# A change to a kernel

A Trainium2 kernel in raw Bass. Each change is traced through the code before it is run; then its result is given, and at the end why.

## The inputs

From the reference program:

~~~python
D_MODEL = 1024
BATCH = 1
SEQ = 512
DEPTH = 2
GRID_W = 64
MIX_WIDTH = 2 * D_MODEL
FOURIER_WIDTH = MIX_WIDTH // 2
N_FOURIER_GROUPS = 4
FOURIER_GROUP = FOURIER_WIDTH // N_FOURIER_GROUPS
ATTN_WIDTH = MIX_WIDTH - FOURIER_WIDTH
HEAD_DIM = 128
N_Q_HEADS = ATTN_WIDTH // HEAD_DIM
N_KV_HEADS = 2
Q_PER_KV = N_Q_HEADS // N_KV_HEADS
KV_WIDTH = N_KV_HEADS * HEAD_DIM
Q_BLOCK = 128
ROPE_THETA = 10000.0
ROPE_AXIS_DIM = HEAD_DIM // 2
RNN_WIDTH = MIX_WIDTH
N_RNN_BLOCKS = 16
RNN_BLOCK = RNN_WIDTH // N_RNN_BLOCKS
CONV_WIDTH = 4
CONV_LEFT = 2
RG_LRU_C = 8.0
NORM_EPS = 1e-6
EVEN_IN_WIDTH = 2 * FOURIER_WIDTH + ATTN_WIDTH + 2 * KV_WIDTH + ATTN_WIDTH
EVEN_SPLITS = (FOURIER_WIDTH,
               2 * FOURIER_WIDTH,
               2 * FOURIER_WIDTH + ATTN_WIDTH,
               2 * FOURIER_WIDTH + ATTN_WIDTH + KV_WIDTH,
               2 * FOURIER_WIDTH + ATTN_WIDTH + 2 * KV_WIDTH)
DEPTH_2 = 1
CHUNK = 64
EPS = 1e-6
GDN_HEADS = 8
GDN_DK = 128
def setup_inputs(seed=0):
    out = dict(first_inputs(seed))
    for name, value in second_inputs(seed + 1).items():
        if name != "x":
            out[name + "_2"] = value
    return out
def setup_inputs(seed=0):
    import zlib
    import numpy as np
    out = dict(_drawn_inputs(seed))
    spreads = {}
    factors = {'q_gain': 8.0,
     'k_gain': 4.675,
     'gate_a_b': 8.0,
     'gate_x_b': 5.785,
     'gdn_out_norm_w_2': 3.96,
     'hgrn_out_norm_w_2': 2.722,
     'norm_xattn_w_2': 5.196,
     'norm_mem_w_2': 5.15,
     'router_group_b_2': 64.0,
     'router_expert_b_2': 30.743,
     'final_norm_w_2': 7.628,
     'norm_ffn_w_2': 8.0}
    for name, (base, spread) in spreads.items():
        noise = np.random.default_rng([zlib.crc32(name.encode()), seed]).standard_normal(out[name].shape)
        drawn = base * np.exp(spread * noise) if base else spread * noise
        out[name] = jnp.asarray(drawn.astype(out[name].dtype))
    for name, factor in factors.items():
        out[name] = (out[name] * factor).astype(out[name].dtype)
    return out
~~~

## The kernel

This version passes the check below. Parts that the changes do not touch are left out, as marked.

~~~python
from contextlib import ExitStack
import numpy as np
import concourse.bass as bass
from concourse import mybir
F32 = mybir.dt.float32
F32R = mybir.dt.float32r
I32 = mybir.dt.int32
U32 = mybir.dt.uint32
ACT = mybir.ActivationFunctionType
ALU = mybir.AluOpType
AX = mybir.AxisListType
P = 128
# ... lines 13 to 15 left out
KD = D // P
# ... lines 17 to 44 left out
def constants():
# ... lines 46 to 53 left out
    def turn(k, s):
        return 2.0 * np.pi * ((s[:, None] * k[None, :]) % SEQ) / SEQ
    even, odd = np.arange(0, half + 1, 2), np.arange(1, half, 2)
    low, up = np.arange(quarter), np.arange(1, quarter + 1)
    out["c_dft_s"] = (np.concatenate([np.cos(turn(even, low)), np.cos(turn(odd, low)), -np.sin(turn(odd, up)),
                                      -np.sin(turn(even[1:-1], up))], 1) / np.sqrt(SEQ)).astype(np.float32)
    out["c_dft_q"] = (np.cos(turn(even, up[-1:])) / np.sqrt(SEQ)).astype(np.float32)
# ... lines 61 to 87 left out
def build(nc, io):
# ... lines 89 to 218 left out
    ident, m_before, ones, iota, m_le, m_gt, m_addT, m_addS = (masks[:, k] for k in range(8))
# ... lines 220 to 238 left out
    psum = [ctx.enter_context(nc.psum_tensor(f"bank{b}", [P, 512], F32)) for b in range(8)]
# ... lines 240 to 329 left out
    normed["mix"] = normed["final"]
# ... lines 331 to 353 left out
    XC = 6
# ... lines 355 to 373 left out
    gs = [[view(f"gs{e}_{k}", r, [P, 2, P], at=at + 1024 * k) for k in range(8)] for e, (r, at) in enumerate(g_at)]
# ... lines 375 to 431 left out
    both = early("both", [P, NT, NE])
    before = middle("before", [P, NT + 1, NE])
# ... lines 434 to 537 left out
    for name, tiles, features in (("even", NT, KD), ("odd", NT, KD), ("final", NT, 0), ("mix", NT, KD), ("mem", MEM // P, KD),
# ... lines 539 to 541 left out
    def at_row(name, t):
        if name == "final":
            return rows_at["final"] + 2 * t + 1
        if name == "mix":
            return rows_at["final"] + 2 * t + 2
        return rows_at[name] + t + 1
    def norm_bank(name, f):
        base = 4 * (pn[{"even": "f_in", "odd": "xr", "mix": "qkv2", "mem": "xk", "x": "xq"}[name]][0] % 2)
        if name == "mem":
            return psum[base + f // 2][:, (f % 2) * MEM:(f % 2) * MEM + MEM]
        return psum[(base + f) % 8][:]
# ... lines 553 to 563 left out
    def _(sp):
# ... lines 565 to 568 left out
        sp.dma_start(ident, io["c_masks"][0]).then_inc(sem("first_in"), 16)
# ... lines 570 to 636 left out
    def _(pool):
# ... lines 638 to 693 left out
        pool.wait_ge(sem("norm_lo"), feat_at["mix"] + KD)
# ... lines 695 to 745 left out
        pool.wait_ge(sem("y_T"), 2 * KD)
        load(resid[:], h_dram.rearrange("(t p) d -> p t d", p=P), "h_back")
        last = panels[pn["br_b"][-1]]
        pool.wait_ge(sem("panel_done"), last["done"] + last["nj"])
        load(mem_tok[:], io["mem_2"][0].rearrange("(t p) d -> p t d", p=P), "mem_in")
        together(pool, 21)
        load(x_gain[:], io["norm_ffn_w_2"].rearrange("a (h p k) -> p (a h) k", p=P, k=4), "router_in")
        pool.memset(w_router[:], 0.0).then_inc(sem("wr_clear"), 1)
        pool.wait_ge(*after("wr_clear", 1))
        load(w_router[:, :, 0:NG], io["router_group_w_2"][0].rearrange("(k p) n -> p k n", p=P), "router_in")
        load(w_router[:, :, NG:R], io["router_expert_w_2"][0].rearrange("(k p) n -> p k n", p=P), "router_in")
        load(b_router[:, 0:NG], io["router_group_b_2"].to_broadcast([P, NG]), "router_in")
        load(b_router[:, NG:], io["router_expert_b_2"].to_broadcast([P, NE]), "router_in")
        for t in range(NT):
            pool.wait_ge(sem("evac_dve"), panels[pn["xo"][1]]["evac_at"][t])
            load(hn_dram[t * P:t * P + P], resid[:, t], "hn_saved")
            if t == 0:
                load(hn_dram[SEQ:], resid[0:1, 0], "hn_saved")
        pool.memset(xg[:], 0.0).then_inc(sem("xg_clear"), 1)
        def gather(part, column):
            pool.indirect_dma_start(out=xg[part], out_offset=None, in_=hn_dram,
                                    in_offset=bass.IndirectOffsetOnAxis(ap=tok_of[part, column:column + 1], axis=0),
                                    bounds_check=SEQ, oob_is_err=False).then_inc(sem("x_rows"), 16)
        pool.wait_ge(sem("hn_saved"), 16 * (NT + 1))
        pool.wait_ge(sem("xg_clear"), 1)
        pool.wait_ge(sem("tok_there"), 1)
        gather(UP, 0)
        pool.wait_ge(sem("tok_there"), 3)
        pool.wait_ge(sem("x_T"), 1)
        gather(slice(0, P), PAIRS)
        for pair in range(1, PAIRS):
            pool.wait_ge(sem("x_T"), pair + 1)
            gather(slice(0, P), pair)
        pool.wait_ge(sem("gu_used"), 2 * NE)
        load(last_gain, io["final_norm_w_2"].rearrange("(a d) -> a d", a=1).to_broadcast([P, D]), "last_in")
        n_over = pool.value_load(over[0:1, OVER:OVER + 1], min_val=0, max_val=OVER)
        with pool.If(n_over > 0):
            for b in range(NE, BLOCKS):
                pool.wait_ge(sem("x_T"), b - NE + GATHERS)
                gather(UP, b)
    @block.tensor
    def _(pe):
        stage_n = [0]
        def stage(wait=True):
            stage_n[0] += 1
            if wait:
                together(pe, stage_n[0])
        def gemm_unit(p, ui, act_in, feature, ntok=SEQ, js=None):
            pan = panels[p]
            m = pan["units"][ui]
            last_unit = ui == len(pan["units"]) - 1
            if js is None:
                js = range(pan["nj"])
            if 0 in js:
                pe.wait_ge(sem("lo_done"), m + 1)
            wh, wl = split_to(m)
            for j in js:
                for k in range(4):
                    kk = 4 * ui + k
                    ah, al = act_in(kk)
                    first, last = kk == 0, last_unit and k == 3
                    c = slice(j * P, j * P + P)
                    if feature:
                        pairs = [(wh[:, k, c], ah), (wl[:, k, c], ah), (wh[:, k, c], al)]
                        out = psum[4 * (p % 2) + j][:, 0:ntok]
                    else:
                        pairs = [(ah[:, c], wh[:, k]), (ah[:, c], wl[:, k]), (al[:, c], wh[:, k])]
                        out = psum[4 * (p % 2) + j][:]
                    for x, (st, mv) in enumerate(pairs):
                        mm = pe.matmul(out, st, mv, start=first and x == 0, stop=last and x == 2)
                if last_unit:
                    mm.then_inc(sem("panel_done"), 1)
            if not last_unit and pan["nj"] - 1 in js:
                mm.then_inc(sem("unit_used"), 1)
        def banks_free(p):
# ... lines 821 to 826 stand in the diff
                for ui in range(len(panels[p]["units"])):
                    gemm_unit(p, ui, act_in, feature, ntok)
        def turn(name, t, fs):
            pe.wait_ge(sem("norm_rows"), at_row(name, t))
            for f in fs:
                tr = pe.transpose(norm_bank(name, f)[:, t * P:t * P + P], normed[name][:, t, f * P:f * P + P], ident)
                if t == NT - 1:
                    tr.then_inc(sem("norm_T"), 1)
        def norm(name, after_panels=None):
            if after_panels is None:
                for t in range(NT):
                    turn(name, t, range(KD))
                return
            for half, p in enumerate(after_panels):
                pe.wait_ge(sem("evac_dve"), panels[p]["at"] + panels[p]["nj"])
                for t in range(NT - 1):
                    turn(name, t, range(4 * half, 4 * half + 4))
            turn(name, NT - 1, range(KD))
        def hT(k):
            return hT_hi[:, k], hT_lo[:, k]
        def hT_as_it_comes(name):
            there = set()
            def f(k):
                if k not in there:
                    there.add(k)
                    pe.wait_ge(sem("norm_lo"), feat_at[name] + k + 1)
                return hT(k)
            return f
        stage()
        pe.wait_ge(sem("first_in"), 32)
        pe.transpose(psum[0][:, 0:KD], prow[0:KD, 0], ident[0:KD, 0:KD]).then_inc(sem("par_T"), 1)
        pe.wait_ge(sem("par_done"), 1)
        norm("even")
        gemm(pn["f_in"], hT_as_it_comes("even"), True)
        stage(wait=False)
        pe.wait_ge(sem("dft_in"), 16 * 6)
        RE, IM = slice(0, HC + 1), slice(HC + 1, GROUP)
        def channels(g):
            if g == 0:
                done = panels[pn["f_in"][0]]
                pe.wait_ge(sem("evac_act"), done["at"] + done["nj"])
            pe.wait_ge(sem("folded"), g + 1)
            at = 0
            for x, part in enumerate((RE, RE, IM, IM)):
                n = part.stop - part.start
                for k in range(2):
                    pe.matmul(psum[g][:, at:at + n], finT[:, 2 * g + k, x * P:x * P + P], dft_c[:, k, part], start=k == 0, stop=k == 1)
                at += n
        def quarter(g):
            if g:
                pe.wait_ge(sem("par_done"), g + 1)
            for k in range(2):
                mm = pe.matmul(psum[4 + g][0:1, RE], finT[:, 2 * g + k, SEQ - 1:SEQ], dft_c[:, k, RE], start=k == 0, stop=k == 1)
            mm.then_inc(sem("z_done"), 1)
        channels(0)
        done = panels[pn["f_in"][1]]
        pe.wait_ge(sem("evac_act"), done["at"] + done["nj"])
        pe.wait_ge(sem("par_in"), 16 * 12)
        for k, n in enumerate((104, 128, 104)):
            pe.transpose(psum[5 + k][:, 0:n], prow[0:n, k], ident[0:n, 0:n]).then_inc(sem("par_T"), 1)
        quarter(0)
        for g in range(1, GROUPS):
            channels(g)
            quarter(g)
        for i in range(KD):
            g, h = i // 2, i % 2
            n = min(i, GROUPS - 1)
            pe.wait_ge(sem("z_act"), (6, 12, 12, 18)[n])
            if n >= 2:
                pe.wait_ge(sem("z_dve"), 6)
            c = [0, HC + 1, GROUP + 1, GROUP + 1 + HC, SEQ]
            pe.matmul(psum[i][:, 0:HS + 1:2], z_re[:, g, h, 0], dft_s[:, c[0]:c[1]], start=True, stop=False)
            pe.matmul(psum[i][:, 0:HS + 1:2], z_q[:, g, h], dft_q[:], start=False, stop=True)
            pe.matmul(psum[i][:, 1:HS:2], z_re[:, g, h, 1], dft_s[:, c[1]:c[2]], start=True, stop=True)
            pe.matmul(psum[i][:, HS + 1:SEQ:2], z_im[:, g, h, 0], dft_s[:, c[2]:c[3]], start=True, stop=True)
            pe.matmul(psum[i][:, HS + 2:SEQ:2], z_im[0:P - 1, g, h, 1], dft_s[0:P - 1, c[3]:c[4]], start=True, stop=True).then_inc(sem("y_done"), 1)
        stage(wait=False)
# ... lines 904 to 917 left out
        stage(wait=False)
# ... lines 919 to 921 left out
        stage(wait=False)
        for t in range(NT):
            pe.wait_ge(sem("rope_done"), t + 1)
            for hg in range(3):
# ... lines 926 to 931 left out
                for h in range(4 * hg, min(4 * hg + 4, NQ + NKV)):
                    src = q_tok[:, t, h * HD:h * HD + HD] if h < NQ else kv_tok[:, t, (h - NQ) * HD:(h - NQ + 1) * HD]
                    tr = pe.transpose(qkT_bank(i)[:, (h % 4) * P:(h % 4) * P + P], src, ident)
                tr.then_inc(sem("qkT_done"), 1)
        stage(wait=False)
# ... lines 937 to 956 left out
        def mix(k):
# ... lines 958 to 965 left out
        for i in range(n_i):
# ... lines 967 to 973 left out
            for k in range(NT):
                tr = pe.transpose(psum[i % 2][:, k * P:k * P + P], probs[i % 4][:, k * P:k * P + P], ident)
            tr.then_inc(sem("at_tr"), 1)
            for j in {n_i - 3: (0, 1), n_i - 2: (2,), n_i - 1: (3,)}.get(i, ()):
                pe.wait_ge(sem("at_exp"), n_i - 3 + j)
                gemm_unit(pn["even_out"][0], 0, mix, False, js=(j,))
        attend(NQ - 2, NT - 1)
        for t in range(NT):
            attend(NQ - 1, t)
        stage(wait=False)
        for ui in range(1, 4):
            gemm_unit(pn["even_out"][0], ui, mix, False)
        gemm(pn["even_out"][1:2], mix, False)
        stage(wait=False)
        norm("odd", pn["even_out"])
        stage(wait=False)
        def tall(p, act_in):
            old = panels[p - 2]
            pe.wait_ge(sem("evac_act" if old["evac"] == "A" else "evac_dve"), old["at"] + old["nj"])
            m = panels[p]["units"][0]
            pe.wait_ge(sem("lo_done"), m + 1)
            wh, wl = split_to(m)
            for j in range(2):
                for k in range(KD):
                    ah, al = act_in(k)
                    c = (k % 2) * 256 + j * P
                    st_h, st_l = wh[:, k // 2, c:c + P], wl[:, k // 2, c:c + P]
                    for x, (st, mv) in enumerate(((st_h, ah), (st_l, ah), (st_h, al))):
                        mm = pe.matmul(tall_bank(p, j)[:], st, mv, start=k == 0 and x == 0, stop=k == KD - 1 and x == 2)
                mm.then_inc(sem("panel_done"), 1)
        def gates(blk):
            src = panels[pn["xr"][blk // 2]]
            pe.wait_ge(sem("evac_dve"), src["at"] + blk % 2 + 1)
            pe.wait_ge(sem(f"gates_in{blk % 2}"), 32 * (blk // 2 + 1))
            for d in range(2):
                for g in range(2):
                    n = 4 * blk + 2 * d + g
                    if n >= 4:
                        pe.wait_ge(sem("gate_sig"), n - 3)
                    pe.matmul(psum[n % 4][:], gate_w[blk % 2][:, g, d], xc[:, blk % XC], start=True, stop=True).then_inc(sem("gate_done"), 1)
        as_it_comes = hT_as_it_comes("odd")
        for s in range(4):
            for q in range(4):
                tall((pn["xr"], pn["r_gate"])[q // 2][2 * s + q % 2], as_it_comes if s == 0 and q == 0 else hT)
                if s or q >= 2:
                    gates(4 * s + q - 2)
        stage(wait=False)
        def rnn_unit(o, u, js=range(NT)):
            if u == 0:
                if o == 0:
                    last = panels[pn["r_gate"][-1]]
                    pe.wait_ge(sem("evac_act"), last["at"] + last["nj"])
                else:
                    pe.wait_ge(sem("gate_sig"), 4 * RB)
            pan = panels[pn["odd_out"][o]]
            m = pan["units"][u]
            if u:
                pe.wait_ge(sem("rp_lo"), u + NT)
            pe.wait_ge(sem("lo_done"), m + 1)
            wh, wl = split_to(m)
            for j in js:
                if u == 0:
                    pe.wait_ge(sem("rp_lo"), j + 1)
                c = slice(j * P, j * P + P)
                for k in range(4):
                    ah, al = rp_hi[:, 4 * u + k, c], rp_lo[:, 4 * u + k, c]
                    for x, (st, mv) in enumerate(((ah, wh[:, k]), (ah, wl[:, k]), (al, wh[:, k]))):
                        mm = pe.matmul(psum[4 * (pn["odd_out"][o] % 2) + j][:], st, mv, start=u == 0 and k == 0 and x == 0,
                                       stop=u == 3 and k == 3 and x == 2)
                if u == 3:
                    mm.then_inc(sem("panel_done"), 1)
            if u < 3:
                mm.then_inc(sem("unit_used"), 1)
        rnn_unit(0, 0)
        gates(14)
        rnn_unit(0, 1)
        gates(15)
        rnn_unit(0, 2)
        for u in range(3):
            rnn_unit(1, u)
        for x, j in SIDE_BY_SIDE:
            rnn_unit(x, 3, (j,))
        stage(wait=False)
        for j in (2, 3):
# ... lines 1058 to 1065 stand in the diff
                ah, al = hT(k)
                for x, (st, mv) in enumerate(((wab_hi[:, k], ah), (wab_lo[:, k], ah), (wab_hi[:, k], al))):
                    mm = pe.matmul(psum[0][0:2 * HEADS], st, mv, start=k == 0 and x == 0, stop=k == KD - 1 and x == 2)
            mm.then_inc(sem("ab_done"), 1)
        def decays_T():
            pe.wait_ge(sem("ab_act"), 1)
            for t in range(NT):
                tr = pe.transpose(psum[1][:, t * 16:t * 16 + 16], ab_rows[:, t * P:t * P + P], ident[0:16, 0:16])
            tr.then_inc(sem("ab_done"), 1)
        def sums_of_decays():
            pe.wait_ge(*after("g_log", 1))
            pe.matmul(psum[2][:, 0:32], m_le, col(GG, 32), start=True, stop=True)
            pe.matmul(psum[2][0:32, 128:256], col(GG, 32), m_le, start=True, stop=True).then_inc(sem("g_cum"), 1)
            pe.matmul(psum[3][:, 0:32], m_gt, col(GG, 32), start=True, stop=True).then_inc(sem("g_cum"), 1)
        def square_sums(a):
            pe.wait_ge(sem("ab_act"), a + 1)
            for f in range(HEADS):
                pe.wait_ge(*after("l2_sq", a * HEADS + f + 1))
                r, g = f // 4, QUARTERS[f % 4]
                mm = pe.matmul(psum[a][g], col(PICK + 1 - r, QW), sq[:, f], start=r == 0, stop=r == 1)
            mm.then_inc(sem("l2_ss"), 1)
        EE = range(4)
        def bank(e, b):
            return psum[2 * e + b]
        def two(e, b, at, f, inc=None):
            for c in range(2):
                mm = pe.matmul(bank(e, b)[:, at + c * P:at + c * P + P], *f(c), start=True, stop=True)
            if inc:
                mm.then_inc(sem(inc), 1)
        def blocks(e, b, at, f, inc=None):
            for c in range(2):
                for r in HALVES:
                    mm = pe.matmul(bank(e, b)[r, at + c * HF:at + c * HF + HF], *f(c, r), start=True, stop=True)
            if inc:
                mm.then_inc(sem(inc), 1)
        def two_T(e, b, at, f, inc=None):
            for c in range(2):
                mm = pe.transpose(bank(e, b)[:, at + c * P:at + c * P + P], f(c), ident)
            if inc:
                mm.then_inc(sem(inc), 1)
        def head(n, e):
            return (n + e) // 2
        def tile(n, f, e, c):
            t = 2 * (e % 2) + c
            return qkvT[:, f * HEADS + head(n, e), t * P:t * P + P]
        def grams(n, es):
            for e in es:
                two(e, 0, 256, lambda c: (tile(n, 1, e, c), tile(n, 1, e, c)), "g_gram")
        def query_products(n, es):
            for e in es:
                if n:
                    pe.wait_ge(sem("g_uw"), 2 * (n - 4 + e) + 2)
                two(e, 1, 256, lambda c: (tile(n, 1, e, c), tile(n, 0, e, c)), "g_qk")
        def others(n, es):
            for e in es:
                pe.wait_ge(sem("g_M"), 2 * (n + e) + 2)
                blocks(e, 0, 0, lambda c, r: (gs[e][2][r, c, r], ident[r, r]), "g_NT")
        def squares_of(n, es):
            for e in es:
                pe.wait_ge(sem("g_N16"), n + e + 1)
                pe.wait_ge(sem("g_M16"), n + e + 1)
                blocks(e, 0, 0, lambda c, r: (nm16[e][r, 1, c], nm16[e][r, 0, c]))
                blocks(e, 0, P, lambda c, r: (nm16[e][r, 0, c], nm16[e][r, 1, c]), "g_2pe")
        as_it_comes = hT_as_it_comes("mix")
        for n, p in enumerate(pn["qkv2"]):
            if n == 11:
                pe.wait_ge(*after("l2_mul", HEADS + 2))
                pe.wait_ge(sem("g_ready"), 1)
                grams(0, (0, 1))
                query_products(0, (0, 1))
            tall(p, as_it_comes if n == 0 else hT)
            if n == 2:
                decays()
            if n == 3:
                decays_T()
            if n == 5:
                sums_of_decays()
                square_sums(0)
            if n == 8:
                square_sums(1)
        stage(wait=False)
        others(0, (0, 1))
        last = panels[pn["qkv2"][-2]]
        pe.wait_ge(sem("evac_dve"), last["at"] + last["nj"])
        grams(0, (2,))
        query_products(0, (2,))
        last = panels[pn["qkv2"][-1]]
        pe.wait_ge(sem("evac_dve"), last["at"] + 1)
        grams(0, (3,))
        squares_of(0, (0, 1))
        others(0, (2, 3))
        squares_of(0, (2, 3))
        for n in range(0, 2 * HEADS, 4):
            if n:
                others(n, EE)
                squares_of(n, EE)
            for e in EE:
                pe.wait_ge(sem("g_2"), n + e + 1)
                blocks(e, 0, 0, lambda c, r: (nm2[e][r, 1, c], nm2[e][r, 0, c]))
                blocks(e, 0, P, lambda c, r: (nm2[e][r, 0, c], nm2[e][r, 1, c]), "g_4pe")
                if n == 0 and e == 3:
                    pe.wait_ge(sem("evac_dve"), last["at"] + last["nj"])
                    query_products(0, (3,))
                pe.wait_ge(sem("g_R1"), n + e + 1)
                blocks(e, 1, 0, lambda c, r: (nm2[e][r, 1, c], g_R[e][r, c]), "g_R2pe")
            for e in EE:
                pe.wait_ge(sem("g_4"), n + e + 1)
                pe.wait_ge(sem("g_R2"), n + e + 1)
                blocks(e, 0, P, lambda c, r: (nm16[e][r, 0, c], nm16[e][r, 1, c]))
                blocks(e, 0, 0, lambda c, r: (nm16[e][r, 1, c], g_R[e][r, c]), "g_R4pe")
            for e in EE:
                pe.wait_ge(sem("g_8"), n + e + 1)
                pe.wait_ge(sem("g_R4"), n + e + 1)
                blocks(e, 1, 0, lambda c, r: (nm2[e][r, 0, c], g_R[e][r, c]), "g_R8pe")
            if n == 0:
                pe.wait_ge(sem("silu2"), 3 * HEADS // 2 - 1)
                pe.wait_ge(*after("l2_mul", 2 * HEADS))
            if n == 12:
                pe.wait_ge(sem("silu2"), 3 * HEADS // 2)
            for e in EE:
                pe.wait_ge(sem("g_R8"), n + e + 1)
                two_T(e, 1, 0, lambda c: tile(n, 1, e, c))
                two_T(e, 1, 256, lambda c: tile(n, 2, e, c), "g_kvT")
            for lv in range(2):
                for e in EE:
                    pe.wait_ge(sem(("g_R8", "g_J0")[lv]), n + e + 1)
                    pe.wait_ge(sem(("g_M32", "g_M64")[lv]), n + e + 1)
                    blocks(e, 0, 0, lambda c, r: (g_R[e][r, c], ident[r, r]))
                    blocks(e, 0, P, lambda c, r: (below[e][r, lv, c], g_R[e][r, c]), f"g_TYpe{lv}")
                for e in EE:
                    pe.wait_ge(sem(f"g_TY{lv}"), n + e + 1)
                    if lv == 0:
                        pe.wait_ge(sem("g_kv"), n + e + 1)
                    blocks(e, 1, 0, lambda c, r: (nm2[e][r, 0, c], nm2[e][r, 1, c]), f"g_Jpe{lv}")
            for e in EE:
                pe.wait_ge(sem("g_J1"), n + e + 1)
                for c in range(2):
# ... lines 1203 to 1208 stand in the diff
                for c in range(2):
                    mm = pe.matmul(bank(e, 1)[UP, c * HF:c * HF + HF], nm2[e][UP, 0, c], nm2[e][UP, 1, c], start=True, stop=True)
                mm.then_inc(sem("g_Jpe2"), 1)
            if n + 4 < 2 * HEADS:
                grams(n + 4, EE)
            for e in EE:
                pe.wait_ge(sem("g_J2"), n + e + 1)
                pe.wait_ge(*after("g_Rd", 2 * (n + e) + 2))
                two(e, 1, 0, lambda c: (gs[e][7][:, c], g_vB[e][:, c]))
                two(e, 1, 256, lambda c: (g_kS[e][:, c], gs[e][7][:, c]), "g_uwpe")
# ... lines 1219 to 1224 stand in the diff
            if t:
                for h in range(HEADS):
                    if h % 4 == 0:
                        pe.wait_ge(*after("s_new", 2 * (t - 1) + h // 4 + 1))
                    mm = pe.matmul(psum[h // 4][:, (h % 4) * P:(h % 4) * P + P], qkvT[:, HEADS + h, ts], s_in[:, h],
                                   start=True, stop=True)
                    if h % 4 == 3:
                        mm.then_inc(sem("s_ws"), 1)
            for h in range(HEADS):
                if h % 4 == 0:
                    pe.wait_ge(*after("s_v", 2 * t + h // 4 + 1))
                    if t:
                        pe.wait_ge(*after("s_o", 2 * (t - 1) + h // 4 + 1))
                out = psum[2 + h // 4][:, (h % 4) * P:(h % 4) * P + P]
                if t:
                    pe.matmul(out, qkvT[:, h, ts], s_in[:, h], start=True, stop=False)
                mm = pe.matmul(out, intraT[:, h, t], vnew[:, h], start=t == 0, stop=True)
                if h % 4 == 3:
                    mm.then_inc(sem("s_ope"), 1)
            if t < NT - 1:
                for h in range(HEADS):
                    mm = pe.matmul(psum[4 + h // 4][:, (h % 4) * P:(h % 4) * P + P], qkvT[:, 2 * HEADS + h, ts], vnew[:, h],
                                   start=True, stop=True)
                    if h % 4 == 3:
                        mm.then_inc(sem("s_ds"), 1)
        def branch(b, w_panels):
            o = u_tok[:].rearrange("p t h d -> p t (h d)") if b == "a" else hintra[:].rearrange("p t h d -> p t (h d)")
            gate = pn["gate_" + b]
            gemm(gate[0:1], hT, True)
            for half in range(2):
                last = panels[(pn["og_" + b] + gate)[1 + half]]
                pe.wait_ge(sem("evac_act"), last["at"] + last["nj"])
                for t in range(NT):
                    pe.wait_ge(sem("y_rows"), t + 1 + (NT if b == "b" else 0))
                    for f in range(4):
                        c = (4 * half + f) * P
                        tr = pe.transpose(psum[4 * (gate[1 - half] % 2) + f][:, t * P:t * P + P], o[:, t, c:c + P], ident)
                        if t == NT - 1:
                            tr.then_inc(sem("y_T"), 1)
            pe.wait_ge(sem("y_lo"), 4 + (KD if b == "b" else 0))
            gemm(gate[1:2], hT, True)
            pe.wait_ge(sem("y_lo"), KD + (KD if b == "b" else 0))
            gemm(w_panels, lambda k: (y_hi[:, k], y_lo[:, k]), True)
        stage()
        pe.wait_ge(sem("hT_back"), 16)
        gemm(pn["og_a"], hT, False)
        branch("a", pn["br_a"])
        stage(wait=False)
        gemm(pn["f"], hT, True)
        gemm(pn["q"], hT, True)
        gemm(pn["i"], hT, False)
        last = panels[pn["i"][-1]]
        pe.wait_ge(sem("evac_act"), last["at"] + last["nj"])
        for h in range(HEADS):
            pe.wait_ge(*after("h_kd", h + 1))
            for t in range(NT):
                tr = pe.transpose(psum[h][:, t * P:t * P + P], forget[:, h, t * P:t * P + P], ident)
            tr.then_inc(sem("h_kdT"), 1)
        for h in range(HEADS):
            pe.wait_ge(*after("h_kdev", h + 1))
            for t in range(NT):
                for r in HALVES:
                    ts = slice(t * P + r.start, t * P + r.stop)
                    mm = pe.matmul(psum[h][r, t * HF:t * HF + HF], hexp[:, h, ts], hqT[:, h, ts], start=True, stop=True)
            mm.then_inc(sem("h_in"), 1)
        stage(wait=False)
        def chunk_sums(t):
            chunks = range(2 if t < NT - 1 else 1)
            for hg in range(2):
                if t:
                    pe.wait_ge(*after("hs_S", HEADS * (2 * t - 1) + 4 * hg + 4))
                else:
                    pe.wait_ge(*after("h_mask", 2 + hg + 1))
                for h in range(4 * hg, 4 * hg + 4):
                    for s in chunks:
# ... lines 1300 to 1331 left out
        stage(wait=False)
# ... lines 1333 to 1336 left out
        stage(wait=False)
# ... lines 1338 to 1342 left out
        stage(wait=False)
# ... lines 1344 to 1347 left out
        for t in range(MEM // P):
            pe.wait_ge(sem("norm_rows"), at_row("mem", t))
            for f in range(KD):
                tr = pe.transpose(norm_bank("mem", f)[:, t * P:t * P + P], mem_xs[:, t, f * P:f * P + P], ident)
# ... lines 1352 to 1359 left out
        for half in range(2):
            last = panels[pn["xv"][half]]
            pe.wait_ge(sem("evac_act"), last["at"] + last["nj"])
            for t in range(NT):
                turn("x", t, range(4 * half, 4 * half + 4))
# ... lines 1365 to 1375 left out
                               start=c == 0, stop=c == 1)
            mm.then_inc(sem("xa_sc"), 1)
        def xattend(h):
            pe.wait_ge(*after("xa_pT", NT * (h + 1)))
            if h:
                pe.wait_ge(*after("xa_lo", 2 * h))
            for c in range(2):
                for m in range(MEM // P):
                    mm = pe.matmul(psum[2 + c][:], xv[:, m, h * XD + c * P:h * XD + c * P + P], xpT[h % 2][:, m],
                                   start=m == 0, stop=m == MEM // P - 1)
                mm.then_inc(sem("xa_av"), 1)
        heads_there = set()
        def attended(k):
            if k not in heads_there:
                heads_there.add(k)
                pe.wait_ge(*after("xa_lo", k + 1))
            return xo_hi[:, k], xo_lo[:, k]
        last = panels[pn["xq"][0]]
        pe.wait_ge(sem("evac_act"), last["at"] + last["nj"])
        for i in range(3):
            xscores(i)
        gemm_unit(pn["xq"][1], 1, hT, True)
        stage(wait=False)
        for i in range(n_x):
            if i + 3 < n_x:
                xscores(i + 3)
            if i == 0:
                last = panels[pn["xq"][1]]
                pe.wait_ge(sem("evac_act"), last["at"] + last["nj"])
            pe.wait_ge(*after("xa_norm", i + 1))
            if i >= 2:
                pe.wait_ge(*after("xa_pT", i - 1))
            for m in range(MEM // P):
                tr = pe.transpose(psum[i % 2][:, m * P:m * P + P], xprobs[i % 4][:, m * P:m * P + P], ident)
            tr.then_inc(sem("xa_tr"), 1)
            if i % NT == 1 and i >= NT:
                xattend(i // NT - 1)
            for j in {n_x - 3: (0, 1), n_x - 2: (2,), n_x - 1: (3,)}.get(i, ()):
                pe.wait_ge(*after("xa_exp", n_x - 3 + j))
                gemm_unit(pn["xo"][0], 0, attended, False, js=(j,))
        xattend(XH - 1)
        stage(wait=False)
        gemm_unit(pn["xo"][0], 1, attended, False)
        banks_free(pn["xo"][1])
        gemm_unit(pn["xo"][1], 0, attended, False)
        turn_bank, out_bank = 4 * (pn["xo"][0] % 2), 4 * (pn["xo"][1] % 2)
        def turn_ffn(t, half):
            last = panels[pn["xo"][half]]
            pe.wait_ge(sem("evac_dve"), last["evac_at"][t if half else NT - 1])
            if half and t == 0:
                pe.wait_ge(*after("hnT_act", 2))
                pe.wait_ge(*after("hnT_dve", 2))
            for f in range(4 * half, 4 * half + 4):
                tr = pe.transpose(psum[turn_bank + f % 4][:, t * P:t * P + P], resid[:, t, f * P:f * P + P], ident)
                if t == NT - 1:
                    tr.then_inc(sem("hnT_pe"), 1)
        def keep_awake(n):
            for _ in range(n):
                pe.matmul(psum[7][:], ident, resid[:, 0, 0:512], start=True, stop=True)
        def logits_of(ks):
            for k in ks:
                pe.wait_ge(*after(("hnT_act", "hnT_dve")[k % 2], k // 2 + 1))
                mm = pe.matmul(psum[out_bank][HALVES[k % 2]], w_router[:, k], hnT[:, k], start=k < 2, stop=k >= KD - 2)
            return mm
        for t in range(NT):
            turn_ffn(t, 0)
        for t in range(NT):
            gemm_unit(pn["xo"][1], 1, attended, False, js=(t,))
            if t:
                turn_ffn(t - 1, 1)
        pe.wait_ge(*after("gain_folded", 1))
        logits_of(range(2))
        turn_ffn(NT - 1, 1)
        logits_of(range(2, KD)).then_inc(sem("rt_pe"), 1)
        pe.wait_ge(*after("rt_act", 1))
        for t in range(NT):
# ... lines 1452 to 1460 stand in the diff
                for half in HALVES:
# ... lines 1462 to 1467 stand in the diff
            for f in range(KD):
                rows = xg[UP, 512 * (f // 4) + f % 4:512 * (f // 4) + 512:4]
                tr = pe.transpose(psum[X_BANK][:, f * BLK:f * BLK + BLK], rows, ident[0:BLK, 0:BLK])
            tr.then_inc(sem("x_T"), 1)
        def pair_T(part, width):
            start = part.start
            for f in range(KD):
                rows = xg[part, 512 * (f // 4) + f % 4:512 * (f // 4) + 512:4]
                out = psum[PAIR_BANKS[f // 4]][:, (f % 4) * P + start:(f % 4) * P + start + width]
                tr = pe.transpose(out, rows, ident[part, part])
            tr.then_inc(sem("x_T"), 1)
        def gate_up(w, x, arrived):
            for f in range(KD):
                if f % 4 == 0:
                    arrived(f // 4)
                    arrived(2 + f // 4)
                for half, rows in enumerate(HALVES):
                    mm = pe.matmul(psum[GU_BANK][rows], x[:, f], w[2 * half + f // 4][:, f % 4], start=f == 0, stop=f == KD - 1)
                if f % 4 == 3:
                    mm.then_inc(sem("gu_used"), 1)
        def acts_T():
            for k in range(FF // P):
                tr = pe.transpose(psum[H_BANK][:, k * P:k * P + P], gu_rows[:, k], ident)
            tr.then_inc(sem("h_T"), 1)
        def down(w, arrived):
            for k in range(FF // P):
                if k % 2 == 0:
                    arrived(4 + k // 2)
                for half, rows in enumerate(HALVES):
                    mm = pe.matmul(psum[Y_BANK][rows], act_h[:, k], w[4 + k // 2][:, 2 * (k % 2) + half], start=k == 0, stop=k == FF // P - 1)
                if k % 2:
                    mm.then_inc(sem("d_used"), 1)
        def sums(y_parts, sel, t, banks, name=None, first=True, last=True):
            for part, y in enumerate(y_parts):
                for half, rows in enumerate(HALVES):
                    mm = pe.matmul(psum[banks[half]][:], sel[rows, t * P:t * P + P], y[rows],
                                   start=first and part == 0, stop=last and part == 1)
                    if part and name:
                        mm.then_inc(sem(name), 1)
        def of(e):
            return (ey_hi[e // (NE - 1)], ey_lo[e // (NE - 1)]), e_sel[e // (NE - 1)]
        def sum_rows(e, t):
            if t == 0:
                pe.wait_ge(sem("ey_lo"), e + 1)
            if e % 2 and t == 2:
                pe.wait_ge(sem("x_out"), e + 3)
            if banks_added(e, t) > 0:
                pe.wait_ge(sem("y_added"), banks_added(e, t))
            sums(*of(e), t, sum_banks(e, t), "y_sum")
        keep_awake(3)
        pe.wait_ge(sem("x_rows"), 16)
        pe.wait_ge(*after("rt_taken", 4))
        pair_T(UP, BLK)
        for e in range(NE):
            pe.wait_ge(sem("x_out"), e + 1)
            gate_up([piece(e, k) for k in range(PIECES)], xT[e % 2], lambda k: pe.wait_ge(*piece_in(e, k)))
            if e == 0:
                lists(6, over_r, over_list[:].rearrange("p n k b -> p n (k b)"))
            if e == NE - 1:
                pe.wait_ge(sem("ey_lo"), NE - 1)
                pe.wait_ge(sem("y_added"), 8 * PAIR)
                sums(*of(PAIR), 0, last_bank[0], last=False)
            elif e:
                sum_rows(e - 1, 0)
                sum_rows(e - 1, 1)
            if e == 0:
                pe.wait_ge(sem("x_rows"), 32)
                pair_T(LOW, BLK)
            elif e % 2 and e + 1 < NE:
                pe.wait_ge(sem("x_rows"), 16 * ((e + 1) // 2 + 2))
                pair_T(slice(0, P), P)
            pe.wait_ge(sem("gu_out"), e + 1)
            acts_T()
            if e == 0:
                keep_awake(1)
# ... lines 1543 to 1551 left out
        with pe.If(n_over > 0):
# ... lines 1553 to 1555 left out
            with pe.Fori(NE, BLOCKS) as b:
                pe.wait_ge(sem("x_out"), b)
                pe.wait_ge(sem("x_rows"), 16 * b + 16 * (GATHERS + 1 - NE))
                pe.matmul(psum[X_BANK][:, 0:BLK], xg[UP, 0:512:4], ident[0:BLK, 0:BLK], start=True, stop=True)
# ... lines 1560 to 1563 left out
                pe.matmul(psum[H_BANK][:, 0:P], gu_rows[:, 0], ident, start=True, stop=True)
# ... lines 1565 to 1574 left out
        def residual(t):
            for half in range(2):
                pe.matmul(psum[last_bank[t][half]][:], ident, resid[:, t, 512 * half:512 * half + 512], start=t == NT - 1, stop=False)
# ... lines 1578 to 1586 left out
    def _(act):
        stage_n = [0]
        next_hi = [0]
        def stage(wait=True):
# ... lines 1591 to 1621 left out
        def to(dst, func=ACT.Copy, **kw):
            return lambda x, j, bank: act.activation(dst(x, j), bank[:], func, **kw)
# ... lines 1624 to 1635 left out
        def norm_T(name, g, hi, nt=NT):
            for f in range(KD):
                act.wait_ge(sem("norm_T"), feat_at[name] + (f | 1 if name == "mem" else f) + 1)
                bank = norm_bank(name, f)
                act.activation(hi[:, f], bank, ACT.Copy, scale=pcol(g + f)).then_inc(sem("norm_hi"), 1)
# ... lines 1641 to 1651 left out
        stage(wait=False)
# ... lines 1653 to 1662 left out
        stage(wait=False)
# ... lines 1664 to 1672 left out
        def qkv_out(x, j, bank):
            for h in range(4 if x < 2 else NKV):
                n = j * (NQ + NKV) + 4 * x + h
                act.activation(squares[n // 32][:, n % 32], bank[:, h * HD:h * HD + HD], ACT.Square, accum_out=col(ST + n))
            return act.activation(q_tok[:, j, x * 512:x * 512 + 512] if x < 2 else kv_tok[:, j], bank[:], ACT.Copy)
# ... lines 1678 to 1681 left out
        stage(wait=False)
# ... lines 1683 to 1689 left out
        stage(wait=False)
# ... lines 1691 to 1719 left out
        stage(wait=False)
        norm_rows("odd", resid, added=pn["even_out"][-1])
        norm_T("odd", G_ODD, hT_hi)
        stage(wait=False)
# ... lines 1724 to 1791 left out
        stage(wait=False)
# ... lines 1793 to 1811 left out
        stage(wait=False)
        for t in range(NT):
# ... lines 1814 to 1816 left out
            act.activation(squared[(2 * t + 1) % 3][:], normed["mix"][:, t], ACT.Square, accum_out=col(T1 + t)).then_inc(sem("norm_ss"), 1)
            act.wait_ge(sem("norm_var"), at_row("mix", t))
            act.activation(col(T2 + t), col(T1 + t), ACT.Sqrt).then_inc(sem("norm_std"), 1)
            act.activation(col(RS + t), col(SS + t), ACT.Sqrt).then_inc(sem("norm_std"), 1)
        norm_T("mix", G_MIX, hT_hi)
# ... lines 1822 to 1914 left out
        stage(wait=False)
# ... lines 1916 to 1942 left out
                act.wait_ge(sem("g_TYpe2"), n + e + 1)
                act.activation(nm2[e][UP, 0], halves(e, 0, 0, P, UP), ACT.Copy).then_inc(sem("g_TY2"), 1)
# ... lines 1945 to 2024 left out
        stage(wait=False)
# ... lines 2026 to 2031 left out
        gemm(pn["xk"], lambda x, j, bank: act.activation(xkT[:, 4 * x + j], bank[:, 0:MEM], ACT.Copy))
# ... lines 2033 to 2068 left out
        stage(wait=False)
# ... lines 2070 to 2125 left out
    def _(dve):
# ... lines 2127 to 2129 left out
        def stage(wait=True):
# ... lines 2131 to 2161 left out
        def add_to(dst):
            def evac(x, j, bank):
                d = dst[:, j, x * 512:x * 512 + 512]
                return dve.tensor_tensor(d, bank[:], d, ALU.add)
# ... lines 2166 to 2186 left out
        def norm_T(name, g, hi, lo, nt=NT):
            for f in range(KD):
                dve.wait_ge(sem("norm_hi"), feat_at[name] + (f | 1 if name == "mem" else f) + 1)
                bank = norm_bank(name, f)
                dve.scalar_tensor_tensor(lo[:, f], bank, pcol(g + f), f32(hi[:, f]), ALU.mult, ALU.subtract).then_inc(sem("norm_lo"), 1)
# ... lines 2192 to 2233 left out
        stage(wait=False)
# ... lines 2235 to 2248 left out
        stage(wait=False)
# ... lines 2250 to 2296 left out
        stage(wait=False)
# ... lines 2298 to 2301 left out
        stage(wait=False)
# ... lines 2303 to 2333 left out
        stage(wait=False)
# ... lines 2335 to 2338 left out
        stage(wait=False)
        def conv(i):
            for j in range(2):
                f = 2 * i + j
                bank, x = tall_bank(pn["xr"][i], j), xc[:, f % XC]
                dve.wait_ge(sem("conv_base"), f + 1)
                dve.wait_ge(sem("panel_done"), tall_end(pn["xr"][i], j))
                def tap(n, dst, src):
                    return dve.scalar_tensor_tensor(x[:, dst], bank[:, src], pcol(CONV_W + n * RB + f), x[:, dst], ALU.mult, ALU.add)
# ... lines 2348 to 2394 left out
        stage(wait=False)
# ... lines 2396 to 2414 left out
        stage(wait=False)
# ... lines 2416 to 2418 left out
        xs_mix = normed["mix"]
# ... lines 2420 to 2426 left out
        def both_variances(t):
            dve.wait_ge(sem("norm_ss"), at_row("mix", t))
# ... lines 2429 to 2464 left out
        norm_T("mix", G_MIX, hT_hi, hT_lo)
# ... lines 2466 to 2529 left out
                    dve.wait_ge(sem("g_TYpe2" if slot == 2 else "g_uwpe"), n + e - 3)
# ... lines 2531 to 2617 left out
                dve.wait_ge(sem("g_TYpe2"), n + e + 1)
# ... lines 2619 to 2650 left out
        def branch(b, w_panels):
# ... lines 2652 to 2679 left out
            if b == "a":
                gemm(w_panels, lambda x, j, bank: dve.tensor_tensor(merged[:, 4 * x + j], bank[:], merged[:, 4 * x + j], ALU.mult))
            else:
                def evac(x, j, bank):
                    f = 4 * x + j
                    own.link(dve.tensor_tensor(gate_b[:, f], bank[:], gate_b[:, f], ALU.mult))
# ... lines 2686 to 2760 left out
        stage(wait=False)
# ... lines 2762 to 2769 left out
        stage(wait=False)
# ... lines 2771 to 2798 left out
        stage(wait=False)
# ... lines 2800 to 2813 left out
        own.link(dve.tensor_tensor(row_end[:], ident[:, BLK - 1:BLK], ident[:, P - 1:P], ALU.add))
        own(dve.tensor_scalar(row_end[:], row_end[:], float(SEQ - NOBODY), float(NOBODY), ALU.mult, ALU.add))
        own(dve.tensor_tensor(fold[:], ident[:, 0:R], ident[:, HF:HF + R], ALU.add))
# ... lines 2817 to 2875 left out
        pos, _, first, further, _ = per_t[0:5]
        r, g_all, g_w = per_t[5], per_t[6][:, 0:NT], per_t[7][:, 0:NT]
        extra, total, start, _ = per_e
# ... lines 2879 to 2926 left out
        def pair_out(e):
            for h, bank in enumerate(PAIR_BANKS):
                rows = psum[bank][:].rearrange("p (k x r) -> p k x r", x=2, r=BLK)[:, :, e % 2]
# ... lines 2930 to 2946 left out
        def add_rows(t, half, bank, name):
            r = resid[:, t, 512 * half:512 * half + 512]
            dve.tensor_tensor(r, psum[bank][:], r, ALU.add).then_inc(sem(name), 1)
# ... lines 2950 to 3042 left out
~~~

## The check

Each version is built for the chip and then run in the instruction-level simulator with its race detector on. The run must end, and the outputs must be finite and agree with the reference within bounds. A version can fail by a data race, a semaphore race, a deadlock, NaN or inf, wrong values, a read of memory that it has not written, or a refusal by the build. The simulator fills memory that was never written with NaN and refuses most reads of bytes that still belong to an earlier tile.

## Change 1, to the kernel above

~~~diff
--- before.py
+++ after.py
@@ -821,6 +821,9 @@
             if p >= 2:
                 old = panels[p - 2]
                 pe.wait_ge(sem("evac_act" if old["evac"] == "A" else "evac_dve"), old["at"] + old["nj"])
+        def unread(n, out):
+            for _ in range(n):
+                pe.transpose(out, ident, ident)
         def gemm(ps, act_in, feature, ntok=SEQ):
             for p in ps:
                 banks_free(p)
@@ -1058,8 +1061,9 @@
             pe.wait_ge(sem("evac_dve"), panels[pn["odd_out"][1]]["evac_at"][j])
             for t in range(2):
                 turn("mix", t, (0, 1, 2, 4, 5, 6) if j == 2 else (3, 7))
-        for t in (2, 3):
-            turn("mix", t, range(KD))
+        turn("mix", 2, range(KD))
+        unread(16, norm_bank("mix", 7)[:, 3 * P:4 * P])
+        turn("mix", 3, range(KD))
         def decays():
             pe.wait_ge(sem("ab_lo"), 1)
             for k in range(KD):
@@ -1203,6 +1207,8 @@
                     pe.matmul(bank(e, 0)[UP, c * HF:c * HF + HF], g_R[e][UP, c], ident[UP, UP], start=True, stop=True)
                     mm = pe.matmul(bank(e, 1)[UP, c * HF:c * HF + HF], gs[e][2][LOW, c, UP], g_R[e][LOW, c], start=True, stop=True)
                 mm.then_inc(sem("g_TYpe2"), 1)
+            if n == 4:
+                unread(9, bank(0, 0)[:, 256:256 + P])
             for e in EE:
                 pe.wait_ge(sem("g_TY2"), n + e + 1)
                 pe.wait_ge(*after("g_Y2", n + e + 1))
@@ -1219,6 +1225,7 @@
             if n + 4 < 2 * HEADS:
                 query_products(n + 4, EE)
         stage()
+        unread(8, psum[2][:, 0:P])
         for t in range(NT):
             s_in = gstate[t % 2]
             ts = slice(t * P, t * P + P)
@@ -1452,9 +1459,11 @@
             mm = pe.matmul(psum[out_bank + 1][:, t * R:t * R + R], logitsT[:, t * P:t * P + P], fold[:], start=True, stop=True)
         mm.then_inc(sem("rt_pe"), 1)
         keep_awake(6)
+        unread(12, psum[7][:, 0:P])
         pe.wait_ge(*after("rt_taken", 1))
         pe.matmul(psum[2][:, 0:(NT + 1) * NE], ones, before[:].rearrange("p t e -> p (t e)"), start=True, stop=False)
         pe.matmul(psum[2][:, 0:NT * NE], m_before, both[:].rearrange("p t e -> p (t e)"), start=False, stop=True).then_inc(sem("rt_pe"), 1)
+        unread(12, psum[7][:, 0:P])
         pe.wait_ge(*after("rt_taken", 2))
         def lists(bank, rows, cols):
             for n in range(2 * NT):
@@ -1462,6 +1471,7 @@
                     mm = pe.matmul(psum[bank][half, 0:cols.shape[2]], rows[:, n], cols[:, n], start=n == 0, stop=n == 2 * NT - 1)
             mm.then_inc(sem("rt_pe"), 1)
         lists(3, hot_r, tok_e)
+        unread(8, psum[7][:, 0:P])
         pe.wait_ge(*after("rt_taken", 3))
         lists(5, hot_r, weight_e[:].rearrange("p n k e -> p n (k e)"))
         def rows_T():
~~~

### Trace

1. The hunks in order.
 - Hunk 1 defines `unread(n, out)`: n `pe.transpose(out, ident, ident)`, with no wait and no increment.
 - Hunk 2 unrolls t = 2, 3 of the "mix" turns and puts 16 transposes into columns 384:512 of `norm_bank("mix", 7)` between them.
 - Hunk 3, at n == 4 only, puts nine transposes into `bank(0, 0)[:, 256:256 + P]`, between the `g_TYpe2` loop and the `g_TY2` waits.
 - Hunk 4 puts eight into `psum[2][:, 0:P]` after `stage()`.
 - Hunks 5 and 6 put 12, 12 and 8 into `psum[7][:, 0:P]` around the routing steps.

2. Operand legality of `unread`. `ident` is `masks[:, 0]`, a [128,128] block that PE already uses as a transpose operand with [128,128] fp32 outputs, as in `turn`. Each `out` is 128 columns of fp32, 512 bytes, inside one 2 KiB bank. `ident` was loaded under `first_in`, and PE passed `pe.wait_ge(sem("first_in"), 32)` at its start. The name is defined in the tensor function before all its calls. Nothing here is illegal.

3. Hunk 2. Could the bank still hold an `odd_out` result that is being read? The j loop waits `evac_dve` at `evac_at[2]`, writes f in (0,1,2,4,5,6), then waits `evac_at[3]` and writes f in (3, 7). Turn 2 over all f already writes bank f = 7 ahead of the new lines. So the bank was free before them.

4. Could the "mix" consumer be reading that bank during the 16 transposes? `norm_T` on ACT waits `feat_at["mix"] + f + 1`, and the increment in `turn` comes only with `if t == NT - 1`, that is t = 3. All of t = 3 follows the additions, and MATMULs complete in program order. The columns 384:512 are then overwritten by `turn("mix", 3, ...)` at f = 7, while columns 0:384 keep their data, since a transpose may clear has_written bits but not bytes. No accumulation is open there. The hunk closes on `if t == NT - 1`.

5. Hunk 3, data first. For e = 0, `bank(0, 0)` is `psum[0]`. Columns 256:512 are written by `two(e, 0, 256, ...)` in `grams`. At n = 4 these hold gram 4, issued near the end of n = 0. `others(4, EE)` waits `g_M` at 2*(4+0)+2 = 10, and `g_N16`, `g_R1` and more follow. The next gram, `grams(8, EE)`, is issued after the new lines. So the bytes at 256:384 look dead at this point, and wrong values from overwriting are unlikely.

6. Hunk 3, the bank. Who else touches `psum[0]` at that moment? For e = 0, PE issues
 `pe.matmul(bank(e, 0)[UP, c * HF:c * HF + HF], g_R[e][UP, c], ident[UP, UP], ...)` for c = 0, 1, then a matmul on `bank(e, 1)` carrying `g_TYpe2`.
 With n = 4 the counter reaches 5 after e = 0, then 6, 7, 8 after e = 1, 2, 3. ACT has
 `act.wait_ge(sem("g_TYpe2"), n + e + 1)` followed by `act.activation(nm2[e][UP, 0], halves(e, 0, 0, P, UP), ACT.Copy).then_inc(sem("g_TY2"), 1)`.
 For e = 0 it is released at 5 and reads bank 0, partitions 64:128, columns 0:128.

7. Does anything hold the nine transposes until that read is over? In PE order they come after the e = 3 matmuls, whose last wait is `g_J1` at 4 + 3 + 1 = 8. The `g_TY2` waits that mark the end of ACT's reads come after the additions: `pe.wait_ge(sem("g_TY2"), n + e + 1)`. So PE may write all 128 partitions of bank 0 while ACT reads partitions 64:128 of the same bank. Columns differ (256:384 against 0:128), but the PSUM page of the Trainium skill says that a TensorE write and a ScalarE read in one bank and quadrant collide even at disjoint columns, and that the guard must go by bank and quadrant. Quadrants 64:96 and 96:128 are shared.

8. Can an indirect order exist? It would need the e = 3 wait on `g_J1` >= 8 to imply that ACT's e = 0 read, released at `g_TYpe2` = 5, is finished. That requires some `g_J1` increment to be ordered behind the e = 0 copy, directly or through other engines. The lines that increment `g_J1` are left out, so this cannot be settled; the printed lines give no such edge. By time, ACT's read starts right after e = 0 while PE still has three short matmul groups, so an overlap with the nine transposes is plausible.

9. How did the code before the change order this bank? After the `g_TYpe2` loop, the next PE writes to `bank(e, 0)` are in `grams(n + 4, EE)`, behind all four `g_TY2` waits. Its columns are also 256:512, disjoint from ACT's read. Those waits served as the bank guard, and the new transposes jump ahead of them.

10. Hunk 4. `stage()` with its default wait calls `together(pe, ...)`, then `psum[2]` gets eight transposes. `psum[2]` is `bank(1, 0)` in the head loop, whose readers belong to the stage before. The first real write there at t = 0 is `out = psum[2 + h // 4]` with `start=t == 0`, which starts anew. The body of `together` is left out; as a barrier across engines it covers this.

11. Hunks 5 and 6. `keep_awake(6)` directly before writes all of `psum[7]`, and `keep_awake(3)` writes it later. Before it, the `hnT_act`/`hnT_dve` waits in `logits_of` and the `evac_at` waits in `turn_ffn` freed banks 4 to 7. Between, PE writes banks 2, 3 and 5 for the routing sums and lists, and no printed reader of bank 7 stands there. The additions land after `rt_pe` increments that concern other banks. These close.

12. Semaphores and progress. `unread` carries no increment, so no threshold moves and no wait gains a second supplier. No cycle of waits is added.

13. Weighing. The one fault is hunk 3: an unordered PE write in `psum[0]` against ACT's copy of `halves(0, 0, 0, P, UP)`, a bank conflict rather than a byte overlap. Remaining doubt is whether the left-out lines order it, or whether disjoint columns escape the detector. Otherwise the values should stay right. The forecast is a data race through the PSUM bank conflict.

Verdict before the run: it fails with a data race (chance of passing: 36 in 100).

### Result

The version failed with a data race.

~~~text
PsumBankConflict: PSUM bank conflict (core 0): PE WRITE(bank0) and the earlier Activation READ(bank0) both use PSUM bank 0, partitions 0-31, and nothing orders them: the earlier instruction is Activation instruction #661 and engine PE is only synchronized with Activation instructions through #656.
Prior Instruction I-14346 : ACT Activation wait:S[g_TYpe2]>=5 out=[dt.float32@nm2_0_173_set:[[256, 64], [1, 128]]] in=[dt.float32@bank0_set:[[512, 64], [1, 128]], 0, 1, 0] func=ActivationFunctionType.Copy  update:S[g_TY2]++1
Current Instruction I-6324 :  PE Matmult out=[dt.float32@bank0_set+256:[[512, 128], [1, 128]]] in=[dt.float32@masks_58_set:[[1408, 128], [1, 128]], dt.float32@masks_58_set:[[1408, 128], [1, 128]]] start_tensor_calc=True stop_tensor_calc=True is_transpose=True tile_size=(128, 128) tile_position=(0, 0) 
~~~

## Trying a fix

Steps 6 and 7 found it: the nine transposes write bank0+256 against the copy that waits `g_TYpe2` >= 5. The message puts `UP` at partitions 0 to 63, not 64 to 127. A repair can await that copy's `g_TY2` increment, count 5.

~~~diff
--- before.py
+++ after.py
@@ -1209,4 +1209,5 @@
                 mm.then_inc(sem("g_TYpe2"), 1)
             if n == 4:
+                pe.wait_ge(sem("g_TY2"), n + 1)
                 unread(9, bank(0, 0)[:, 256:256 + P])
             for e in EE:
~~~

At n = 4 the wait asks for `g_TY2` >= 5, which the e = 0 copy supplies after `g_TYpe2` reaches 5. PE has already issued that matmul, and the next loop starts with the same wait, so no cycle arises. The nine transposes then follow the read of bank 0. What remains is a left-out reader of bank 0, or a fault at `psum[2]` or `psum[7]` that this race hid; both look unlikely. Chance of passing: 85 in 100.

The patched version passed the check.

The run confirms that the wait for `g_TY2` >= 5 before the nine transposes removes the reported race, and nothing further fails; the patched version was not run on a chip. The patch cures the fault with a wait that the next loop makes anyway, and keeps every `unread` call. It gives up any overlap of those nine transposes with ACT's e = 0 copy.

## Why change 1 failed

The deciding rule is that PSUM is guarded by bank and quadrant, not by address; the Trainium skill's PSUM page states it and the check applies it. Before the change the next PE write to `bank(e, 0)` was in `grams(n + 4, EE)`, behind all four `g_TY2` waits.

The same page says that a TensorE write overlapping a ScalarE read raises `PSUM_COLLISION` and mostly spoils the read, so a run on a chip would report that error, and ACT's copy would likely be wrong, whenever the two overlap in time; no chip run is shown.

The trace in hindsight. Step 7 decided it, and step 9 named the bank guard that was bypassed. Three statements are false. Step 6, "partitions 64:128", and step 7, "ACT reads partitions 64:128": the message puts the conflict on partitions 0-31 and shows the ACT input as 64 partitions with no offset, so `UP` is 0:64. The printed `xg[UP, ...]` transposed against `ident[0:BLK, 0:BLK]` points the same way. Step 7, "Quadrants 64:96 and 96:128 are shared": the shared ones are 0-31, named in the message, and 32-63.

Step 8 rested on left-out `g_J1` lines; synchronization only through #656 settles that no indirect edge covers #661. The doubt in step 13 about disjoint columns is settled too: +256 against columns 0:128 was reported. The patched version keeps the other `unread` calls as they were, so the closures for those places hold under the checker.

To carry over. When PE writes are added to a PSUM bank whose columns look dead, look for another engine's read or write of any columns in the same bank and quadrants, and check that semaphore waits, direct or through other engines, order the two accesses.
